# A change to a kernel

A Trainium2 kernel in Tile for eight cores. Each change is traced through the code before it is run; then its result is given, and at the end why.

## The inputs

From the reference program:

~~~python
D_MODEL = 1024
BATCH = 1
SEQ = 1024
DEPTH = 2
CHUNK = 64
LEFT_CHUNKS = 8
BAND_CHUNKS = LEFT_CHUNKS + 1
BAND = BAND_CHUNKS * CHUNK
HEAD_DIM = 64
MIX_WIDTH = D_MODEL
RWKV_WIDTH = MIX_WIDTH // 2
ATT_WIDTH = MIX_WIDTH - RWKV_WIDTH
RWKV_HEADS = RWKV_WIDTH // HEAD_DIM
ATT_HEADS = ATT_WIDTH // HEAD_DIM
DECAY_LORA = 64
AAA_LORA = 64
GATE_LORA = 128
RWKV_COLS = 3 * RWKV_WIDTH + DECAY_LORA + AAA_LORA + GATE_LORA
IN_COLS = RWKV_COLS + 3 * ATT_WIDTH
MAX_REL = 2 * CHUNK
CONV_WIDTH = 31
D_FF = 4 * D_MODEL
NORM_EPS = 1e-6
LN_EPS = 1e-5
GN_EPS = 64e-5
kernel_name = "rwkv7_chunkattn_conformer_hybrid"
~~~

The reference program's inputs, by name, type and shape, before any split over the cores:

~~~text
x: bfloat16 [1, 1024, 1024]
l0_norm_mix: bfloat16 [1024]
l0_w_in: bfloat16 [1024, 3328]
l0_shift_mu: bfloat16 [1792]
l0_w0: bfloat16 [512]
l0_w2: bfloat16 [64, 512]
l0_a0: bfloat16 [512]
l0_a2: bfloat16 [64, 512]
l0_g2: bfloat16 [128, 512]
l0_k_k: bfloat16 [512]
l0_k_a: bfloat16 [512]
l0_r_k: bfloat16 [512]
l0_lnx_w: bfloat16 [512]
l0_lnx_b: bfloat16 [512]
l0_rel_bias: bfloat16 [8, 257]
l0_w_out: bfloat16 [1024, 1024]
l0_norm_ffn: bfloat16 [1024]
l0_ffn_up: bfloat16 [1024, 4096]
l0_ffn_down: bfloat16 [4096, 1024]
l1_norm_mix: bfloat16 [1024]
l1_pw1: bfloat16 [1024, 2048]
l1_pw1_b: bfloat16 [2048]
l1_dw: bfloat16 [31, 1024]
l1_dw_b: bfloat16 [1024]
l1_ln_w: bfloat16 [1024]
l1_ln_b: bfloat16 [1024]
l1_pw2: bfloat16 [1024, 1024]
l1_pw2_b: bfloat16 [1024]
l1_norm_ffn: bfloat16 [1024]
l1_ffn_up: bfloat16 [1024, 4096]
l1_ffn_down: bfloat16 [4096, 1024]
final_norm: bfloat16 [1024]
~~~

## The kernel

This version passes the check below. Parts that the changes do not touch are left out, as marked.

~~~python
import math
import concourse.bass as bass
from concourse.libnrt import PhysicalAddress, get_dma_mask_from_physical, logical_to_physical_core_id
from concourse import mybir
F32 = mybir.dt.float32
BF = mybir.dt.bfloat16
ALU = mybir.AluOpType
ACTF = mybir.ActivationFunctionType
AX = mybir.AxisListType
PSUM = bass.MemoryType.PSUM
GROUP = [list(range(8))]
CORES = ("core_a", "core_b", "hbm")
T = 1024
D = 1024
P = 128
KT = 8
FF = 4096
def core_of(arm, rank):
    logical = arm.logical - arm.logical % 8 + rank
    return PhysicalAddress.from_phys(logical_to_physical_core_id(logical, arm.node_id_4), node_id=arm.node_id_4)
EPS = 1e-6
LN_EPS = 1e-5
GN_EPS = 64e-5
KAPPA = math.exp(-0.5)
NEG = -1e30
def input_shard_spec():
    c = CORES
    return {
        "l0_k_k": (c,),
        "l0_k_a": (c,),
        "l0_r_k": (c,),
        "l0_lnx_w": (c,),
        "l0_lnx_b": (c,),
        "l0_rel_bias": (c, None),
        "l1_dw": (None, c),
        "l1_dw_b": (c,),
    }
def kernel(tc, ins, outs):
    nc = tc.nc
    V, S, G, PE = nc.vector, nc.scalar, nc.gpsimd, nc.tensor
# ... lines 41 to 44 left out
    with contextlib.ExitStack() as top:
        cp = top.enter_context(tc.tile_pool(name="const", bufs=1))
        wp = top.enter_context(tc.tile_pool(name="wstream", bufs=4))
        mixer = contextlib.ExitStack()
        mp = mixer.enter_context(tc.tile_pool(name="mix", bufs=1))
        mp2 = mixer.enter_context(tc.tile_pool(name="mix2", bufs=2))
        lp = mixer.enter_context(tc.tile_pool(name="late", bufs=1))
        lp2 = mixer.enter_context(tc.tile_pool(name="late2", bufs=2))
        levels = contextlib.ExitStack()
        zp = levels.enter_context(tc.tile_pool(name="levels", bufs=1))
        early = contextlib.ExitStack()
        ep_ = early.enter_context(tc.tile_pool(name="early", bufs=1, side="right"))
        xtp = early.enter_context(tc.tile_pool(name="xtok", bufs=1, side="right"))
        ep2 = early.enter_context(tc.tile_pool(name="early2", bufs=2, side="right"))
        ppt = mixer.enter_context(tc.tile_pool(name="psT", bufs=4, space=PSUM))
        ppb = mixer.enter_context(tc.tile_pool(name="psB", bufs=1, space=PSUM))
        ppa = mixer.enter_context(tc.tile_pool(name="psA", bufs=1, space=PSUM))
        def bank(shape=(P, 512), dt=F32):
            return ppt.tile(list(shape), dt, name="bk", tag="t")
        def bankb(shape=(P, 512), dt=F32):
            return ppb.tile(list(shape), dt, name="bkb", tag="b")
        def banka(shape=(P, 512), dt=F32, tag="a"):
            return ppa.tile(list(shape), dt, name="bk" + tag, tag=tag)
        turn = [0]
        def banks(shape=(P, 512), dt=F32):
            turn[0] += 1
            return banka(shape, dt, tag="s" if turn[0] % 2 else "x")
        sync_dep = mybir.DependencyInfo(mybir.DependencyClass.Sync, mybir.DependencyReason.DATA)
        def behind(inst, first):
            tc.add_manual_dep(inst.ins, first.ins.name, sync_dep, reason="frees the queue for the exchange")
        S.preload_act_table_set("natural_log_exp_and_others")
        win = ep_.tile([P, KT, 640], BF, name="win")
# ... lines 77 to 79 left out
        prow = cp.tile([32, P], BF, name="prow")
        prm = cp.tile([P, 32], F32, name="prm")
        omp = cp.tile([P, 32], F32, name="omp")
        colix = {"g0": 0, "mu_l": 8, "mu_r": 10, "mu_k": 11, "mu_v": 12, "k_k": 13, "k_a": 14, "r_k": 15, "lnx_w": 16, "lnx_b": 17}
        mu = ins["l0_shift_mu"]
        w2p = ep_.tile([P, 512], BF, name="w2p")
        a2p = ep_.tile([P, 512], BF, name="a2p")
        g2 = ep_.tile([P, 512], BF, name="g2")
        V.memset(w2p[64:128, :], 0.0)
        V.memset(a2p[0:64, :], 0.0)
        Wz = zp.tile([P, 7, 2, 512], BF, name="Wz")
        def xload(t):
            if t < 7:
                xt = Wz[:, t, :, :].rearrange("p b c -> p (b c)")
            else:
                xt = xtp.tile([P, D], BF, name="xtok")[:]
            xts.append(xt)
            sync.dma_start(out=xt, in_=xsrc[:, t, :])
        zeros = cp.tile([P, P], BF, name="zeros")
        V.memset(zeros[:], 0.0)
        ident = cp.tile([P, P], BF, name="ident")
        G.memset(ident[:], 1.0)
        G.affine_select(out=ident[:], in_=ident[:], compare_op=ALU.is_equal, fill=0.0, base=0,
                        pattern=[[-1, P]], channel_multiplier=1)
        irep3 = ident[:].unsqueeze(1).broadcast_to([P, 4, P])
        def wload(i, off):
            sync.dma_start(out=win[:, :, i * 64 : (i + 1) * 64], in_=wsrc[:, :, bass.ds(pid * 64 + off, 64)])
        S.dma_start(out=prow[0:8, :], in_=ins["l0_norm_mix"].rearrange("(k p) -> k p", p=P))
# ... lines 108 to 120 left out
        prow2 = cp.tile([72, P], BF, name="prow2")
        lix = {}
        nrow = 0
        for nm, src, n in (
            ("g_f0", "l0_norm_ffn", 8),
            ("g_m1", "l1_norm_mix", 8),
            ("pw1_b", "l1_pw1_b", 16),
            ("ln_w", "l1_ln_w", 8),
            ("ln_b", "l1_ln_b", 8),
# ... lines 130 to 136 left out
        dwr = cp.tile([32, P], BF, name="dwr")
# ... lines 138 to 140 left out
        G.dma_start(out=prow[8:10, :], in_=mu[1536:1792].rearrange("(k p) -> k p", p=P))
        G.dma_start(out=w2p[64:65, :], in_=ins["l0_w0"].rearrange("(o d) -> o d", o=1))
        G.dma_start(out=a2p[0:1, :], in_=ins["l0_a0"].rearrange("(o d) -> o d", o=1))
        for h in range(2):
            G.dma_start(out=prow[10:13, 64 * h : 64 * h + 64], in_=muh[:, bass.ds(pid * 64, 64)])
        for nm in ("k_k", "k_a", "r_k", "lnx_w", "lnx_b"):
# ... lines 147 to 150 left out
        tbc = mp.tile([P, 2], BF, name="tbc")
        G.dma_start(out=tbc[:], in_=tb[0:1, 1:257].rearrange("o (b p) -> p (o b)", p=P))
        lastb = mp.tile([1, 1], BF, name="last")
        G.dma_start(out=lastb[:], in_=tb[0:1, 256:257])
        def pc(name, j=0):
            return prm[:, colix[name] + j : colix[name] + j + 1]
        def om(name, j=0):
            return omp[:, colix[name] + j : colix[name] + j + 1]
        epst = cp.tile([P, 3], F32, name="epst")
        for i, e in enumerate((EPS, GN_EPS, LN_EPS)):
            V.memset(epst[:, i : i + 1], e)
        xT = ep_.tile([P, KT, T + 1], BF, name="xT")
        G.memset(xT[:, :, 0:1], 0.0)
        def rsqrt(dst, src, i, pool, scale=1.0):
            sd = pool.tile(list(dst.shape), F32, name="lnv", tag="lnv%d" % dst.shape[-1])
            S.activation(sd[:], src, ACTF.Ln, bias=epst[:, i : i + 1], scale=scale)
            return S.activation(dst, sd[:], ACTF.Exp, scale=-0.5)
        thp = ep_.tile([P, P], BF, name="thp")
        xap = ep_.tile([P, P], BF, name="xap")
        sg = ep_.tile([P, P], BF, name="sg")
# ... lines 171 to 174 left out
        jrev = mp.tile([P, P], BF, name="jrev")
        V.memset(jrev[:], 1.0)
        G.affine_select(out=jrev[:], in_=jrev[:], compare_op=ALU.is_equal, fill=0.0, base=-(P - 1),
                        pattern=[[1, P]], channel_multiplier=1)
        blk1 = mp.tile([P, P], BF, name="blk1")
        V.memset(blk1[:], 0.0)
        blk64 = mp.tile([P, P], BF, name="blk64")
# ... lines 182 to 186 left out
        qT = mp.tile([P, T], BF, name="qT")
        kT = mp.tile([P, T], BF, name="kT")
        vat = mp.tile([P, 8, P], BF, name="vat")
# ... lines 190 to 192 left out
        smask = zp.tile([P, 512], BF, name="smask")
# ... lines 194 to 196 left out
        for i in range(3):
            pt = mp.tile([P, 513], BF, name=f"praw{i}")
            G.memset(pt[0:64, 0:1], 0.0)
            praws.append(pt)
        onesD = cp.tile([P, P], BF, name="onesD")
        G.memset(onesD[:], 1.0 / D)
        cblk = mp.tile([P, P], BF, name="cblk")
        V.tensor_sub(out=cblk[:], in0=ident[:], in1=blk64[:])
        i64 = mp.tile([P, 64], BF, name="i64")
        V.tensor_copy(out=i64[0:64, :], in_=ident[0:64, 0:64])
        V.tensor_copy(out=i64[64:128, :], in_=ident[64:128, 64:128])
        pg0 = cp.tile([P, 8], F32, name="pg0")
        pps = bank((P, 32), BF)
        PE.transpose(pps[:, 0:8], prow[0:8, :], ident[0:8, 0:8])
        V.tensor_copy(out=pg0[:], in_=pps[:, 0:8])
        pg0b = cp.tile([P, 8], BF, name="pg0b")
        V.tensor_copy(out=pg0b[:], in_=pps[:, 0:8])
        for kk in range(KT):
            G.tensor_scalar_mul(win[:, kk, 64:128], win[:, kk, 64:128], pg0[:, kk : kk + 1])
        sqj = ep_.tile([P, D], BF, name="sqj")
        ssx = ep_.tile([P, 8], F32, name="ssx")
        rsx = ep_.tile([P, 8], F32, name="rsx")
        warm = bankb()
        last = {}
        def x_stats(tp0):
            for t in (tp0, tp0 + 1):
                last["sq"] = S.activation(sqj[:], xts[t], ACTF.Square, accum_out=ssx[:, t : t + 1])
            rsqrt(rsx[:, tp0 : tp0 + 2], ssx[:, tp0 : tp0 + 2], 0, ep2, scale=1.0 / D)
            hxs = []
            for t in (tp0, tp0 + 1):
                hx = ep_.tile([P, D], BF, name=f"hx{t % 4}")
                last["hx"] = V.tensor_scalar_mul(hx[:], xts[t], rsx[:, t : t + 1])
                hxs.append(hx)
            return hxs
        def x_transpose(tp0, hxs):
            for t, hx in zip((tp0, tp0 + 1), hxs):
                tp = bank((P, KT, P), BF)
                for kk in range(KT):
                    tr = PE.transpose(tp[:, kk, :], hx[:, kk * P : (kk + 1) * P], ident[:])
                with tc.issue_after(tr.ins):
                    PE.matmul(warm[:], lhsT=zeros[:], rhs=qT[:, 0:512], start=True, stop=True)
                xdst = xT[:, :, 1 + t * P : 1 + (t + 1) * P]
                xevac = S.copy(out=xdst, in_=tp[:]) if t in (4, 6) else V.tensor_copy(out=xdst, in_=tp[:])
            return xevac
        hq = {0: x_stats(0)}
        for tp0 in range(0, KT, 2):
            if tp0 + 2 < KT:
                hq[tp0 + 2] = x_stats(tp0 + 2)
            if tp0 + 2 == KT:
                for kk in range(KT):
                    lw = win[:, kk, 384:640]
                    with tc.issue_after(last["sq" if kk < 4 else "hx"].ins):
                        if kk < 4:
                            S.mul(out=lw, in_=lw, mul=pg0[:, kk : kk + 1])
                        else:
                            V.tensor_scalar_mul(lw, lw, pg0[:, kk : kk + 1])
            xevac = x_transpose(tp0, hq[tp0])
        pps = bank((P, 32), BF)
        PE.transpose(pps[:, 0:18], prow[0:18, :], ident[0:18, 0:18])
        V.tensor_copy(out=prm[:, 0:18], in_=pps[:, 0:18])
        V.tensor_scalar(omp[:, 0:18], prm[:, 0:18], -1.0, 1.0, ALU.mult, ALU.add)
        pmask = mp.tile([P, 4, P], BF, name="pmask")
        for i, (val, strict) in enumerate(((-1.0, 1), (1.0, 0), (1.0, 1), (1.0, 0))):
            V.memset(pmask[:, i, :], val)
            G.affine_select(out=pmask[:, i, :], in_=pmask[:, i, :], compare_op=ALU.is_ge, fill=0.0,
                            base=-strict, pattern=[[1, P]], channel_multiplier=-1)
        lmask = zp.tile([P, 7, P], BF, name="lmask")
        def block_mask(lv, put):
            s = 1 << lv
            nb = P // (2 * s)
            view = lmask[:, lv, :].rearrange("p (b w) -> p b w", w=2 * s)[:, :, 0:s]
            put(G.memset(view, 1.0))
            G.affine_select(out=view, in_=view, compare_op=ALU.is_ge, fill=0.0, base=-s,
                            pattern=[[-2 * s, nb], [0, s]], channel_multiplier=1)
            return G.affine_select(out=view, in_=view, compare_op=ALU.is_ge, fill=0.0, base=2 * s - 1,
                                   pattern=[[2 * s, nb], [0, s]], channel_multiplier=-1)
        G.memset(lmask[:], 0.0)
        for lv in range(3):
            block_mask(lv, lambda inst: None)
        def project(i, after, ps=None, lo=0, hi=KT):
            if ps is None:
                ps = banks() if i == 2 else bank()
            with tc.issue_after(after.ins):
                for kk in range(lo, hi):
                    for h in range(2):
                        PE.matmul(ps[64 * h : 64 * h + 64, :], lhsT=win[:, kk, i * 64 : i * 64 + 64],
                                  rhs=xT[:, kk, 1 + 512 * h : 1 + 512 * h + 512], start=kk == 0, stop=kk == KT - 1,
                                  skip_group_check=True)
            return ps
        def project_k(lo, hi, after):
            with tc.issue_after(after.ins):
                for kk in range(lo, hi):
                    for h in range(2):
                        PE.matmul(k_ps[64 * h : 64 * h + 64, :], lhsT=win[:, kk, 64:128],
                                  rhs=xT[:, kk, 1 + 512 * h : 1 + 512 * h + 512], start=kk == 0, stop=kk == KT - 1,
                                  skip_group_check=True)
# ... lines 293 to 297 left out
        zwa = ep_.tile([P, 8, P], BF, name="zwa")
        zg = ep_.tile([64, 8, P], BF, name="zg")
        Zz = mp.tile([P, 3, 12, P], BF, name="Zz")
        tc.keep_in_program_order(S.preload_act_table_set("sigmoid_and_others"))
        for i in range(2):
            psl = bank()
            for kk in range(KT):
                loramm = PE.matmul(psl[:, 0 : P + 1], lhsT=win[:, kk, 384 + i * P : 384 + (i + 1) * P], rhs=xT[:, kk, bass.ds(pid * P, P + 1)],
                          start=kk == 0, stop=kk == KT - 1)
            ql = ep2.tile([P, P], F32, name="lq")
            with tc.issue_after(m1i.ins) if i else contextlib.nullcontext():
                V.tensor_scalar_mul(ql[:], psl[:, 0:P], pc("mu_l", i))
            m1 = ep2.tile([P, P], F32, name="lm")
            m1i = V.scalar_tensor_tensor(out=m1[:], in0=psl[:, 1 : P + 1], scalar=om("mu_l", i), in1=ql[:],
                                   op0=ALU.mult, op1=ALU.add)
            if i == 0:
                S.activation(thp[0:64, :], m1[0:64, :], ACTF.Tanh)
                V.tensor_copy(out=xap[64:128, :], in_=m1[64:128, :])
            else:
                S.activation(sg[:], m1[:], ACTF.Sigmoid)
        project_k(0, 2, loramm)
        for hb in range(2):
            sl = slice(4 * hb, 4 * hb + 4)
            zps = bank((P, 4, P))
            for i in range(4):
                s = 4 * hb + i
# ... lines 324 to 329 left out
        for hb in range(2):
            gps = bank((64, 4, P))
            for s in range(4):
                zgmm = PE.matmul(gps[:, s, :], lhsT=g2[:, (4 * hb + s) * 64 : (4 * hb + s + 1) * 64], rhs=sg[:], start=True, stop=True)
            zgcopy = V.tensor_copy(out=zg[:, 4 * hb : 4 * hb + 4, :], in_=gps[:])
        x0T = cp.tile([P, KT, P], BF, name="x0T")
        x0t = mp.tile([P, D], BF, name="x0t")
# ... lines 337 to 341 left out
        with tc.collective(replica_groups=GROUP, shared_outs=[Zz[:]], sems=3) as cc:
            for q, src in ((0, zwa[0:64]), (1, zwa[64:128]), (2, zg[:])):
                inc = 0
                for dst in (Zz[0:64, q, 4:12, :], Zz[64:128, q, 0:8, :]):
                    inc += cc.remote_dma_broadcast_einops(dst, src, remote_sem=cc.sems[q], rearrange="R p S t -> S p R t")
                if q == 2:
                    zflag = cp.tile([1, 8], BF, name="zflag")
                    gate_z = tc.keep_in_program_order(G.memset(zflag[:], 0.0))
                cc.wait_inc(cc.sems[q], inc, acquire=[Zz[:, q, :, :]])
        for lv in range(3, 7):
            lml = block_mask(lv, lambda inst: behind(inst, gate_z))
        def mix(i, nm, after=None):
            pt = praws[i]
            qm = mp2.tile([P, 512], BF, name="qm")
            mx = mp.tile([P, 512], BF, name=f"pmix{i}")
            with tc.issue_after(after.ins) if after is not None else contextlib.nullcontext():
                V.tensor_copy(out=pt[64:128, 0:1], in_=pt[0:64, 512:513])
                V.tensor_scalar_mul(qm[:], pt[:, 0:512], pc(nm))
                V.scalar_tensor_tensor(out=mx[:], in0=pt[:, 1:513], scalar=om(nm), in1=qm[:], op0=ALU.mult, op1=ALU.add)
            return mx
        project_k(2, KT, zgmm)
        kraw = S.copy(out=praws[1][:, 1:513], in_=k_ps[:])
        with tc.issue_after(kraw.ins):
            for kk in range(4):
                S.mul(out=win[:, kk, 192:384], in_=win[:, kk, 192:384], mul=pg0[:, kk : kk + 1])
        r_ps = project(0, zgmm)
        v_ps = project(2, zgmm, hi=4)
        km = mix(1, "mu_k")
        erow = mp.tile([1, 768], BF, name="erow")
        eps_ = banka((1, 256))
# ... lines 372 to 377 left out
        edram = nc.dram_tensor("edram", [1, 768], BF)
        sync.dma_start(out=edram[:, :], in_=erow[:])
        brev = mp.tile([P, 640], BF, name="brev")
# ... lines 381 to 383 left out
        yrecv = cp.tile([P, 8, P], BF, name="yrecv")
        ysend = mp.tile([P, 8, P], BF, name="ysend")
        def m3(t):
            return t[:].rearrange("p (m t) -> p m t", t=P)
        sig = Zz[:, 0, 4:8, :].rearrange("p a b -> p (a b)")
        ag = Zz[:, 1, 4:8, :].rearrange("p a b -> p (a b)")
        gg = Zz[:, 2, 4:8, :].rearrange("p a b -> p (a b)")
        kmk = zp.tile([P, 512], BF, name="kmk")
        kmki = V.tensor_scalar_mul(kmk[:], km[:], pc("k_k"))
        ksq = zp.tile([P, 512], BF, name="ksq")
        S.activation(ksq[:], kmk[:], ACTF.Square)
        kn_ps = bank()
        knmm = PE.matmul(kn_ps[:], lhsT=blk1[:], rhs=ksq[:], start=True, stop=True)
        kfl = zp.tile([P, 512], F32, name="kfl")
        kinv = zp.tile([P, 512], BF, name="kinv")
# ... lines 399 to 401 left out
        cum = zp.tile([P, 512], F32, name="cum")
        scan = V.tensor_tensor_scan(out=cum[:], data0=smask[:], data1=sig, initial=0.0, op0=ALU.mult, op1=ALU.add)
        with tc.issue_after(scan.ins):
            for lv in range(2):
                V.memset(Wz[:, lv, :, :].rearrange("p b c -> p (b c)"), 0.0)
        kkn = mp.tile([P, 512], BF, name="kkn")
        with tc.issue_after(scan.ins):
            V.scalar_tensor_tensor(out=kkn[:], in0=kinv[:], scalar=1e12, in1=kmk[:], op0=ALU.min, op1=ALU.mult)
        ep = mp.tile([P, 4, P + 1], BF, name="ep")
        G.memset(ep[:, :, 0:1], 1.0)
        cum3 = cum[:].rearrange("p (m t) -> p m t", t=P)
        em = mp.tile([P, 4, P], BF, name="em")
        pcf = mp.tile([P, 4], F32, name="pcf")
        with tc.issue_after(lnset.ins):
            S.activation(ep[:, :, 1 : P + 1], cum3, ACTF.Exp, scale=-KAPPA)
            S.activation(em[:], cum3, ACTF.Exp, scale=KAPPA)
            exps = S.activation(pcf[:].unsqueeze(2), cum3[:, :, P - 1 : P], ACTF.Exp, scale=-KAPPA)
        def project_qk(n, after):
            sl = slice(512 * n, 512 * n + 512)
            qk_ps = banka((P, 512), tag="s" if n else "a")
            with tc.issue_after(after.ins):
                for kk in range(KT):
                    PE.matmul(qk_ps[:, 0:512], lhsT=win[:, kk, 192:320], rhs=xT[:, kk, 1 + 512 * n : 1 + 512 * n + 512],
                              start=kk == 0, stop=kk == KT - 1)
            with tc.issue_after(exps.ins):
                S.mul(out=qT[0:64, sl], in_=qk_ps[0:64, 0:512], mul=0.125)
                S.copy(out=kT[0:64, sl], in_=qk_ps[64:128, 0:512])
        project(2, knmm, v_ps, 4)
        project_qk(0, knmm)
        with tc.issue_after(exps.ins):
            for i, ps in ((0, r_ps), (2, v_ps)):
                S.copy(out=praws[i][:, 1:513], in_=ps[:])
        ab = mp.tile([P, 512], BF, name="ab")
        V.tensor_tensor(out=ab[:], in0=kkn[:], in1=ag, op=ALU.mult)
        AR = mp.tile([P, 4, 2, P], BF, name="AR")
        V.tensor_tensor(out=AR[:, :, 0, :], in0=m3(kkn), in1=ep[:, :, 0:P], op=ALU.mult)
        Bh = mp.tile([P, 4, P], BF, name="Bh")
        bh = V.tensor_tensor(out=Bh[:], in0=m3(ab), in1=em[:], op=ALU.mult)
        with tc.issue_after(bh.ins):
            V.memset(brev[64:128, 576:640], NEG)
            V.memset(brev[0:64, 0:64], NEG)
        early.close()
        wp2 = top.enter_context(tc.tile_pool(name="wstream2", bufs=6, side="right", reuse_waits="tile"))
        chunks = {}
        wnext = [0]
        def wtile(b):
            i = wnext[0] % 15
            wnext[0] += 1
            pool = wp if i < 4 else wp2 if i < 10 else wp3 if i < 13 else wp4
            return pool.tile([P, 4096], BF, name="wchunk")[:].rearrange("p (a b) -> p a b", b=b)
        gates = [gate_z]
        def gate(inst):
            tc.add_manual_dep(inst.ins, gates[-1].ins.name, sync_dep, reason="exchange goes first")
        def wchunk(key, src, shape):
            v = wtile(shape[1])
            gate(sync.dma_start(out=v, in_=src))
            chunks[key] = v
# ... lines 459 to 492 left out
        for _ in range(10):
            next(weights)
        for lv in range(2, 7):
            with tc.issue_after(lml.ins):
                behind(G.memset(Wz[:, lv, :, :].rearrange("p b c -> p (b c)"), 0.0), bh)
        PL = zp.tile([P, 8, P], BF, name="PL")
        PW = lp.tile([P, 8, 3, P], BF, name="PW")
        for grp in range(2):
            sl = slice(64 * grp, 64 * grp + 64)
            ps = bank((P, 4, P))
            for m in range(4):
                plmm = PE.matmul(ps[:, m, :], lhsT=Bh[sl, m, :], rhs=AR[sl, m, 0, :], start=True, stop=True)
            V.tensor_tensor(out=PL[:, 4 * grp : 4 * grp + 4, :], in0=ps[:], in1=pmask[:, 0:1, :].broadcast_to([P, 4, P]), op=ALU.mult)
        def attend(a, first=bh):
            nk = min(5, a + 1)
            k0 = (a - nk + 1) * P
            j0 = (5 - nk) * P
            n = nk * P
            n1 = min(n, 512)
            sc = abank if a == 7 else banka((P, 512), tag="x" if a % 2 else "s")
            parts = [(sc[:, 0:n1], 0, n1)]
            nm = lp2.tile([P, 2], F32, name="nmax")
            with tc.issue_after(plmm.ins):
                PE.matmul(parts[0][0], lhsT=jrev[:], rhs=brev[:, j0 : j0 + n1], start=True, stop=False)
                PE.matmul(parts[0][0], lhsT=qT[:, a * P : (a + 1) * P], rhs=kT[:, k0 : k0 + n1], start=False, stop=True)
            with tc.issue_after(first.ins):
                V.tensor_reduce(out=nm[:, 0:1], in_=parts[0][0], axis=AX.X, op=ALU.max, negate=True)
            if n > 512:
                parts.append((far[:, a - 4, :], 512, n))
                V.tensor_tensor(out=nm[:, 0:1], in0=nm[:, 0:1], in1=fmax[:, a - 4 : a - 3], op=ALU.min)
            pr = lp2.tile([P, 640], BF, name="prob")
            sm = lp2.tile([P, 2], F32, name="psum_")
            with tc.issue_after(lnset.ins):
                for i, (ps, lo, hi) in enumerate(parts):
                    last["exp"] = S.activation(pr[:, lo:hi], ps, ACTF.Exp, bias=nm[:, 0:1], accum_out=sm[:, i : i + 1])
            rs = lp2.tile([P, 1], F32, name="prs")
            if n > 512:
                V.tensor_tensor(out=sm[:, 0:1], in0=sm[:, 0:1], in1=sm[:, 1:2], op=ALU.add)
            V.reciprocal(out=rs[:], in_=sm[:, 0:1])
            V.tensor_scalar_mul(pr[:, 0:n], pr[:, 0:n], rs[:])
            own = a > 4
            ptp = (sc if own else abank)[:, 0:320].bitcast(BF).rearrange("p (i t) -> p i t", t=P)
            ops = sc[:, 320:448] if own else abank[:, 0:128]
            for i in range(nk):
                PE.transpose(ptp[:, i, :], pr[:, i * P : (i + 1) * P], ident[:])
            pts = lp2.tile([P, 5, P], BF, name="probT")
            S.copy(out=pts[:, 0:nk, :], in_=ptp[:, 0:nk, :])
            for i in range(nk):
                last["pv"] = PE.matmul(ops, lhsT=vat[:, a - nk + 1 + i, :], rhs=pts[:, i, :], start=i == 0, stop=i == nk - 1)
            S.copy(out=ysend[64:128, a, :], in_=ops[64:128])
        def pair(c):
            h, m = divmod(c, 4)
            sl = slice(64 * h, 64 * h + 64)
            ps = banks((P, 3, P))
            PE.matmul(ps[:, 0, :], lhsT=Bh[sl, m, :], rhs=AR[sl, m, 1, :], start=True, stop=True)
            PE.matmul(ps[:, 1:3, :].rearrange("p a b -> p (a b)"), lhsT=Kh[sl, m, :],
                      rhs=AR[sl, m, :, :].rearrange("p a b -> p (a b)"), start=True, stop=True)
            V.tensor_tensor(out=PW[:, c, :, :], in0=ps[:], in1=pmask[:, 1:4, :], op=ALU.mult)
        Xn = lp.tile([P, 8, P], BF, name="Xn")
        Gx = lp.tile([P, 8, P], BF, name="Gx")
        Bt = lp.tile([P, 8, 64], BF, name="Bt")
        Kt = lp.tile([P, 8, 64], BF, name="Kt")
        st = []
        for grp in range(2):
            Ts = zp.tile([P, 4, P], BF, name=f"Ts{grp}")
            TTs = lp.tile([P, 4, P], BF, name=f"TTs{grp}")
            V.tensor_copy(out=Ts[:], in_=irep3)
            V.tensor_copy(out=TTs[:], in_=irep3)
            Tp = bank((P, 4, P))
            TTp = bank((P, 4, P))
            st.append((Ts, TTs, Tp, TTp))
        lastw = [None]
        def start_group(grp, after):
            with tc.issue_after(after.ins):
                for ps in st[grp][2:]:
                    PE.matmul(ps[:], lhsT=ident[:], rhs=irep3, start=True, stop=False, skip_group_check=True)
        Wp2 = bankb((P, 2, 4, 64))
        def level_mask(lv, grp):
            Ts = st[grp][0]
            s = 1 << lv
            for i in range(4):
                lastw[0] = PE.matmul(Wp2[:, grp, i, :].rearrange("p (b w) -> p b w", w=s), lhsT=PL[:, 4 * grp + i, :],
                          rhs=cols(Ts, i, 0, s), start=True, stop=True, skip_group_check=True)
            Wm = Wz[:, lv, grp, :].rearrange("p (i b w) -> p i b w", i=4, w=2 * s)[:, :, :, 0:s]
            msk = lmask[:, lv : lv + 1, :].broadcast_to([P, 4, P]).rearrange("p i (b w) -> p i b w", w=2 * s)[:, :, :, 0:s]
            return V.tensor_tensor(out=Wm, in0=Wp2[:, grp, :, :].rearrange("p i (b w) -> p i b w", w=s), in1=msk, op=ALU.mult)
        def cols(t, i, odd, s):
            return t[:, i, :].rearrange("p (b w) -> p b w", w=2 * s)[:, :, odd * s : odd * s + s]
        def half(t, odd, s):
            return t.rearrange("p i (b w) -> p (i b) w", w=2 * s)[:, :, odd * s : odd * s + s]
        def level_grow(lv, grp):
            Ts, TTs, Tp, TTp = st[grp]
            s = 1 << lv
            Wm = Wz[:, lv, grp, :].rearrange("p (i t) -> p i t", t=P)
            if lv < 6:
                for i in range(4):
                    PE.matmul(cols(Tp, i, 0, s), lhsT=TTs[:, i, :], rhs=cols(Wm, i, 0, s), start=False, stop=lv == 5,
                              skip_group_check=True)
            for i in range(4):
                PE.matmul(cols(TTp, i, 1, s), lhsT=Wm[:, i, :], rhs=cols(TTs, i, 1, s), start=False, stop=lv == 6,
                          skip_group_check=True)
            if lv < 6:
                S.copy(out=half(Ts[:], 0, s), in_=half(Tp[:], 0, s))
            S.copy(out=half(TTs[:], 1, s), in_=half(TTp[:], 1, s))
        start_group(0, plmm)
        level_mask(0, 0)
        start_group(1, lastw[0])
        mask0 = level_mask(0, 1)
        rm = mix(0, "mu_r", mask0)
        V.tensor_tensor(out=AR[:, :, 1, :], in0=m3(rm), in1=ep[:, :, 1 : P + 1], op=ALU.mult)
        t1 = lp2.tile([P, 512], BF, name="t1")
        with tc.issue_after(mask0.ins):
            V.tensor_scalar(t1[:], ag, pc("k_a"), om("k_a"), ALU.mult, ALU.add)
        k2 = lp.tile([P, 512], BF, name="k2")
        V.tensor_tensor(out=k2[:], in0=km[:], in1=t1[:], op=ALU.mult)
        Kh = lp.tile([P, 4, P], BF, name="Kh")
        V.tensor_tensor(out=Kh[:], in0=m3(k2), in1=em[:], op=ALU.mult)
        for lv in range(7):
            level_grow(lv, 0)
            if lv < 6:
                level_mask(lv + 1, 0)
            level_grow(lv, 1)
            if lv < 6:
                level_mask(lv + 1, 1)
        va_ps = banka((P, 8, 64))
        for t in range(8):
            with tc.issue_after(plmm.ins):
                for kk in range(KT):
                    PE.matmul(va_ps[:, t, :], lhsT=xT[:, kk, 1 + t * P : 1 + (t + 1) * P], rhs=win[:, kk, 320:384],
                              start=kk == 0, stop=kk == KT - 1)
        with tc.issue_after(exps.ins):
            S.copy(out=vat[:, :, 64:128], in_=va_ps[:])
        levels.close()
        wp3 = top.enter_context(tc.tile_pool(name="wstream3", bufs=3, side="right", reuse_waits="tile"))
        for _ in range(3):
            next(weights)
        abank = banka((P, 512))
        attend(0)
        attend(1)
        project_qk(1, plmm)
        vm = mix(2, "mu_v", mask0)
        vc_ps = banks((P, 4, P))
        for m in range(4):
            PE.matmul(vc_ps[:, m, :], lhsT=vm[:, m * P : (m + 1) * P], rhs=cblk[:], start=True, stop=True)
        Vc = mp.tile([P, 8, 64], BF, name="Vc")
        S.copy(out=Vc[:].rearrange("p (h m) c -> p m h c", h=2), in_=vc_ps[:].rearrange("p m (h c) -> p m h c", h=2))
        for c in range(4):
            pair(c)
        attend(2)
        attend(3)
        for c in range(4, 8):
            pair(c)
        for src, dst in ((AR[:, :, 0, :], Gx[:, :, 0:64]),):
            tp = banks((P, 4, P), BF)
            for m in range(4):
                PE.transpose(tp[:, m, :], src[:, m, :], ident[:])
            V.tensor_copy(out=dst.rearrange("p (h m) c -> p m h c", h=2), in_=tp[:].rearrange("p m (h c) -> p m h c", h=2))
        g2_ps = banks((P, 8, 64))
        for c in range(8):
            PE.matmul(g2_ps[:, c, :], lhsT=PW[:, c, 1, :], rhs=Vc[:, c, :], start=True, stop=True)
        V.tensor_copy(out=Gx[:, :, 64:128], in_=g2_ps[:])
        e2 = lp.tile([P, 4, P], BF, name="e2")
        behind(G.tensor_tensor(out=e2[:], in0=em[:], in1=ep[:, :, P : P + 1].broadcast_to([P, 4, P]), op=ALU.mult), bh)
        Bb = lp.tile([P, 4, P], BF, name="Bb")
        behind(G.tensor_tensor(out=Bb[:], in0=m3(ab), in1=e2[:], op=ALU.mult), bh)
        Kb = lp.tile([P, 4, P], BF, name="Kb")
        behind(G.tensor_tensor(out=Kb[:], in0=m3(k2), in1=e2[:], op=ALU.mult), bh)
        for src, dst in ((Bb[:], Bt[:]), (Kb[:], Kt[:])):
            tp = banks((P, 4, P), BF)
            for m in range(4):
                PE.transpose(tp[:, m, :], src[:, m, :], ident[:])
            V.tensor_copy(out=dst.rearrange("p (h m) c -> p m h c", h=2), in_=tp[:].rearrange("p m (h c) -> p m h c", h=2))
        diagP = lp.tile([P, 4, 64], F32, name="diagP")
        behind(G.tensor_tensor(out=diagP[:], in0=i64[:].unsqueeze(1).broadcast_to([P, 4, 64]),
                            in1=pcf[:].unsqueeze(2).broadcast_to([P, 4, 64]), op=ALU.mult), bh)
        far = bankb((P, 4, P))
        fmax = lp.tile([P, 4], F32, name="fmax")
        for a in range(4, 8):
            PE.matmul(far[:, a - 4, :], lhsT=jrev[:], rhs=brev[:, 512:640], start=True, stop=False)
            PE.matmul(far[:, a - 4, :], lhsT=qT[:, a * P : (a + 1) * P], rhs=kT[:, a * P : (a + 1) * P], start=False, stop=True)
        V.tensor_reduce(out=fmax[:], in_=far[:], axis=AX.X, op=ALU.max, negate=True)
        for grp in range(2):
            TTs = st[grp][1]
            xp = bank((P, 4, P))
            for i in range(4):
                PE.matmul(xp[:, i, :], lhsT=TTs[:, i, :], rhs=Gx[:, 4 * grp + i, :], start=True, stop=True)
            if grp:
                xneg = V.tensor_scalar_mul(Xn[:, 4 * grp : 4 * grp + 4, :], xp[:], -1.0)
            else:
                S.mul(out=Xn[:, 4 * grp : 4 * grp + 4, :], in_=xp[:], mul=-1.0)
        attend(4, xneg)
        attend(5, xneg)
        mt_ps = bank((P, 4, 64))
        n_ps = bank((P, 4, 64))
        for c in range(8):
            h, m = divmod(c, 4)
            PE.matmul(mt_ps[64 * h : 64 * h + 64, m, :], lhsT=Xn[:, c, 0:64], rhs=Bt[:, c, :], start=True, stop=True,
                      skip_group_check=True)
            if c < 7:
                h, m = divmod(c + 1, 4)
                o = n_ps[64 * h : 64 * h + 64, m, :]
                PE.matmul(o, lhsT=Bt[:, c, :], rhs=Xn[:, c, 64:128], start=True, stop=False, skip_group_check=True)
                PE.matmul(o, lhsT=Kt[:, c, :], rhs=Vc[:, c, :], start=False, stop=True, skip_group_check=True)
        MT = lp.tile([P, 4, 64], BF, name="MT")
        V.tensor_tensor(out=MT[:], in0=mt_ps[:], in1=diagP[:], op=ALU.add)
        Nf = lp.tile([P, 4, 64], F32, name="Nf")
        S.copy(out=Nf[0:64, 1:4, :], in_=n_ps[0:64, 1:4, :])
        S.copy(out=Nf[64:128, :, :], in_=n_ps[64:128, :, :])
        St = lp.tile([P, 4, 64], BF, name="St")
        V.tensor_copy(out=St[0:64, 1, :], in_=Nf[0:64, 1, :])
        q_ps = bank((P, 4, P))
        for c in range(8):
            h, m = divmod(c, 4)
            sl = slice(64 * h, 64 * h + 64)
            PE.matmul(q_ps[sl, m, :], lhsT=Xn[:, c, 0:64], rhs=PW[:, c, 0, :], start=True, stop=True, skip_group_check=True)
        Q = lp.tile([P, 4, P], BF, name="Q")
        V.tensor_tensor(out=Q[:], in0=q_ps[:], in1=AR[:, :, 1, :], op=ALU.add)
        ya = bank((P, 3, P))
        yb = bank((P, 1, P))
        PE.matmul(ya[:], lhsT=zeros[:], rhs=ident[:].unsqueeze(1).broadcast_to([P, 3, P]), start=True, stop=False, skip_group_check=True)
        PE.matmul(yb[:], lhsT=zeros[:], rhs=ident[:].unsqueeze(1), start=True, stop=False, skip_group_check=True)
        def yout(c):
            h, m = divmod(c, 4)
            return (ya[:, m, :] if m < 3 else yb[:, 0, :])[64 * h : 64 * h + 64]
        for c in range(8):
            PE.matmul(yout(c), lhsT=Xn[:, c, 64:128], rhs=PW[:, c, 0, :], start=False, stop=False, skip_group_check=True)
            PE.matmul(yout(c), lhsT=Vc[:, c, :], rhs=PW[:, c, 2, :], start=False, stop=c == 0, skip_group_check=True)
        for c in range(1, 8):
            h, m = divmod(c, 4)
            sl = slice(64 * h, 64 * h + 64)
            if c < 7:
                h2, m2 = divmod(c + 1, 4)
                sl2 = slice(64 * h2, 64 * h2 + 64)
                sp = bank((P, 64))
                PE.matmul(sp[sl2, :], lhsT=MT[sl, m, :], rhs=St[sl, m, :], start=True, stop=True)
                laststate = V.tensor_tensor(out=St[sl2, m2, :], in0=sp[sl2, :], in1=Nf[sl2, m2, :], op=ALU.add)
            PE.matmul(yout(c), lhsT=St[sl, m, :], rhs=Q[sl, m, :], start=False, stop=True, skip_group_check=True)
        for a in range(6, 8):
            attend(a, xneg)
        rkp = lp.tile([P, 512], BF, name="rkp")
        V.scalar_tensor_tensor(out=rkp[:], in0=rm[:], scalar=pc("r_k"), in1=k2[:], op0=ALU.mult, op1=ALU.mult)
        bon_ps = bank()
        PE.matmul(bon_ps[:], lhsT=blk1[:], rhs=rkp[:], start=True, stop=True)
        bv = lp.tile([P, 512], BF, name="bv")
        with tc.issue_after(laststate.ins):
            V.tensor_tensor(out=bv[:], in0=bon_ps[:], in1=vm[:], op=ALU.mult)
        wg = lp.tile([P, 512], BF, name="wg")
        behind(G.tensor_scalar_mul(wg[:], gg, pc("lnx_w")), bh)
        bg = lp.tile([P, 512], BF, name="bg")
        with tc.issue_after(laststate.ins):
            V.scalar_tensor_tensor(out=bg[:], in0=bv[:], scalar=pc("lnx_b"), in1=gg, op0=ALU.add, op1=ALU.mult)
        ysq = lp.tile([P, 512], BF, name="ysq")
        yw = lp.tile([P, 512], BF, name="yw")
        rg = lp.tile([P, 512], BF, name="rg")
        yn = lp.tile([P, 512], BF, name="yn")
        for y_ps, lo, hi in ((ya, 0, 384), (yb, 384, 512)):
            y2 = y_ps[:].rearrange("p a b -> p (a b)")
            with tc.issue_after(last["exp"].ins):
                S.activation(ysq[:, lo:hi], y2, ACTF.Square)
            var_ps = bank()
            PE.matmul(var_ps[:, lo:hi], lhsT=blk64[:], rhs=ysq[:, lo:hi], start=True, stop=True)
            V.tensor_tensor(out=yw[:, lo:hi], in0=y2, in1=wg[:, lo:hi], op=ALU.mult)
            rsqrt(rg[:, lo:hi], var_ps[:, lo:hi], 1, lp2)
            V.tensor_tensor(out=yn[:, lo:hi], in0=yw[:, lo:hi], in1=rg[:, lo:hi], op=ALU.mult)
            for h in range(2):
                sl = slice(64 * h, 64 * h + 64)
                o = ysend[0:64, 4 * h + lo // P : 4 * h + hi // P, :].rearrange("p a b -> p (a b)")
                V.tensor_tensor(out=o, in0=yn[sl, lo:hi], in1=bg[sl, lo:hi], op=ALU.add)
        prl = cp.tile([P, 72], F32, name="prl")
        pps = banks((P, 72), BF)
        with tc.issue_after(last["pv"].ins):
            PE.transpose(pps[:, 0:nrow], prow2[0:nrow, :], ident[0:nrow, 0:nrow])
        V.tensor_copy(out=prl[:, 0:nrow], in_=pps[:, 0:nrow])
        def pl(name, j=None):
            i, n = lix[name]
            if j is None:
                return prl[:, i : i + n]
            return prl[:, i + j : i + j + 1]
        dw_ps = banks((P, 4, 8))
        for s in range(4):
            for g in range(4):
# ... lines 774 to 776 left out
        dwc = cp.tile([P, 4, 8], F32, name="dwc")
        V.tensor_copy(out=dwc[:], in_=dw_ps[:])
        i32 = cp.tile([P, 32], BF, name="i32")
        for s in range(4):
            V.tensor_copy(out=i32[32 * s : 32 * s + 32, :], in_=ident[32 * s : 32 * s + 32, 32 * s : 32 * s + 32])
        tp = banks((P, KT, P), BF)
        with tc.issue_after(last["pv"].ins):
            for kk in range(KT):
                awake = PE.transpose(tp[:, kk, :], x0t[:, kk * P : (kk + 1) * P], ident[:])
        V.tensor_copy(out=x0T[:], in_=tp[:])
        idle = bank()
        with tc.issue_after(awake.ins):
            for _ in range(5):
                PE.matmul(idle[:], lhsT=zeros[:], rhs=brev[:, 0:512], start=True, stop=True)
        with tc.collective(replica_groups=GROUP, shared_outs=[yrecv[:]], sems=1) as cc:
            (s_y,) = cc.sems
            inc = cc.remote_dma_broadcast_einops(yrecv[:], ysend[:], remote_sem=s_y, rearrange="R p S t -> S p R t")
            yflag = cp.tile([1, 8], BF, name="yflag")
            gates.append(tc.keep_in_program_order(G.memset(yflag[:], 0.0)))
            cc.wait_inc(s_y, inc, acquire=[yrecv[:]])
        mixer.close()
        wp4 = top.enter_context(tc.tile_pool(name="wstream4", bufs=2, reuse_waits="tile"))
        for _ in range(15):
            next(weights)
        tp_ = top.enter_context(tc.tile_pool(name="tok", bufs=1))
        tp2 = top.enter_context(tc.tile_pool(name="tok2", bufs=2))
        pb = top.enter_context(tc.tile_pool(name="psT", bufs=4, space=PSUM))
        pu = top.enter_context(tc.tile_pool(name="psU", bufs=4, space=PSUM))
        gfin = tp_.tile([P, D], BF, name="gfin")
        G.dma_start(out=gfin[:], in_=ins["final_norm"].rearrange("(o d) -> o d", o=1).broadcast_to([P, D]))
        wconv = tp_.tile([P, 32, 32], BF, name="wconv")
# ... lines 808 to 813 left out
        identf = tp_.tile([P, P], F32, name="identf")
        V.tensor_copy(out=identf[:], in_=ident[:])
        vconv = tp_.tile([P, 4, 1056], BF, name="vconv")
# ... lines 817 to 820 left out
        def wide():
            return [pb.tile([P, 4, P], F32, name="wide") for _ in range(2)]
        def narrow():
            return pu.tile([P, 4, P], F32, name="narrow")
        def zero_fill(ps):
            for half in ps:
                PE.matmul(half[:].rearrange("p a b -> p (a b)"), lhsT=zeros[:], rhs=zfill[:],
                          start=True, stop=False, skip_group_check=True)
        zfill = cp.tile([P, 512], BF, name="zfill")
        behind(G.memset(zfill[:], 0.0), bh)
        def halves_last(n, last):
            order = [(k, d) for k in range(n - last) for d in range(KT)]
            for hb in range(2):
                order += [(k, d) for k in range(n - last, n) for d in range(4 * hb, 4 * hb + 4)]
            return order
        def bc_k(ap):
            return ap.unsqueeze(2).broadcast_to([P, KT, P])
        def mean_square_ps(sq):
            ps = narrow()
            for kk in range(KT):
                PE.matmul(ps[:, 0, :], lhsT=onesD[:], rhs=sq[:, kk, :], start=kk == 0, stop=kk == KT - 1)
            return ps
        lastrs = [None]
        def keep_awake(n, after):
            ps = narrow()
            with tc.issue_after(after.ins):
                for _ in range(n):
                    PE.matmul(ps[:].rearrange("p a b -> p (a b)"), lhsT=zeros[:], rhs=zfill[:], start=True, stop=True)
        def norm_in(xres, gname, tag):
            hg = tp_.tile([P, KT, P], BF, name="hg" + tag, tag="hg")
            sq = tp_.tile([P, KT, P], BF, name="sq" + tag, tag="sq")
            gb = pl(gname).unsqueeze(2)
            for hb in range(2):
                sl = slice(4 * hb, 4 * hb + 4)
                V.tensor_tensor(out=hg[:, sl, :], in0=xres[:, sl, :], in1=gb[:, sl, :].broadcast_to([P, 4, P]), op=ALU.mult)
                S.activation(sq[:, sl, :], xres[:, sl, :], ACTF.Square)
            ps = mean_square_ps(sq)
            rstd = tp_.tile([P, P], F32, name="rs" + tag)
            lastrs[0] = rsqrt(rstd[:], ps[:, 0, :], 0, tp2)
            return hg, rstd
        x1 = tp_.tile([P, KT, P], F32, name="x1", tag="xa")
        ps = wide()
# ... lines 863 to 869 left out
        def ffn_hidden(layer, hg, rstd, consume):
            for j in range(8):
# ... lines 872 to 877 left out
                rl = tp2.tile([P, 4, P], BF, name="rl")
                V.scalar_tensor_tensor(out=rl[:].rearrange("p a b -> p a b"), in0=ps[:], scalar=0.0,
                                       in1=rstd[:].unsqueeze(1).broadcast_to([P, 4, P]), op0=ALU.max, op1=ALU.mult)
                hid = tp_.tile([P, 4, P], BF, name=f"hid{j}")
# ... lines 882 to 884 left out
        yall = tp_.tile([P, 8, D], BF, name="yall")
# ... lines 886 to 888 left out
        ps = wide()
# ... lines 890 to 894 left out
        x2 = tp_.tile([P, KT, P], F32, name="x2", tag="xb")
# ... lines 896 to 899 left out
        usend = tp_.tile([P, KT, P], BF, name="usend")
        with tc.issue_after(lastrs[0].ins):
            sigset = tc.keep_in_program_order(S.preload_act_table_set("sigmoid_and_others"))
        for j in range(4):
# ... lines 904 to 909 left out
            zs = tp2.tile([P, 4, P], F32, name="zs")
# ... lines 911 to 913 left out
            for i in range(2):
                d = 2 * j + i
                gt = tp2.tile([P, P], F32, name="gt")
# ... lines 917 to 922 left out
        with tc.collective(replica_groups=GROUP, shared_outs=[vconv[:]], sems=1) as cc:
# ... lines 924 to 930 left out
            uflag = cp.tile([1, 8], BF, name="uflag")
# ... lines 932 to 934 left out
        x2b = tp_.tile([P, KT, P], F32, name="x2b", tag="xa")
        V.tensor_tensor(out=x2b[:], in0=x2[:], in1=bc_k(pl("pw2_b")), op=ALU.add)
        keep_awake(20, lastglu)
        csend = tp_.tile([P, 8, P], BF, name="csend")
# ... lines 939 to 947 left out
        crecv = tp_.tile([P, KT, P], BF, name="crecv")
        with tc.collective(replica_groups=GROUP, shared_outs=[crecv[:]], sems=1) as cc:
            (s_c,) = cc.sems
            inc = cc.remote_dma_broadcast_einops(crecv[:], csend[:], remote_sem=s_c, rearrange="R p S t -> S p R t")
            cflag = cp.tile([1, 8], BF, name="cflag")
# ... lines 953 to 956 left out
        csq = tp_.tile([P, KT, P], BF, name="csq")
        V.tensor_tensor(out=csq[:, 0:4, :], in0=crecv[:, 0:4, :], in1=crecv[:, 0:4, :], op=ALU.mult)
# ... lines 959 to 965 left out
        mean = tp_.tile([P, P], F32, name="mean")
        V.tensor_copy(out=mean[:], in_=st_ps[:, 0, :])
        meanb = tp_.tile([P, P], BF, name="meanb")
        V.tensor_copy(out=meanb[:], in_=mean[:])
        var = tp_.tile([P, P], F32, name="var")
        V.tensor_tensor(out=var[:], in0=mean[:], in1=mean[:], op=ALU.mult)
        V.tensor_tensor(out=var[:], in0=st_ps[:, 1, :], in1=var[:], op=ALU.subtract)
        V.tensor_scalar_max(var[:], var[:], 0.0)
        rln = tp_.tile([P, P], BF, name="rln")
# ... lines 975 to 978 left out
        cn = tp_.tile([P, KT, P], BF, name="cn")
        V.tensor_tensor(out=cn[:], in0=crecv[:], in1=meanb[:].unsqueeze(1).broadcast_to([P, KT, P]), op=ALU.subtract)
        act = tp_.tile([P, KT, P], BF, name="act")
# ... lines 982 to 989 left out
        ps = wide()
# ... lines 991 to 994 left out
        x3 = tp_.tile([P, KT, P], F32, name="x3", tag="xb")
# ... lines 996 to 1000 left out
        x3t = tp_.tile([P, KT, P], F32, name="x3t", tag="xa")
# ... lines 1002 to 1009 left out
        x4 = tp_.tile([P, D], F32, name="x4", tag="xb")
        junk = tp_.tile([P, D], BF, name="junk")
        ss = tp_.tile([P, 3], F32, name="ss")
        rs = tp_.tile([P, 1], F32, name="rs")
# ... lines 1014 to 1026 left out
        yo = tp_.tile([P, D], BF, name="yo")
        V.tensor_scalar_mul(yo[:, 0:512], x4[:, 0:512], rs[:])
        S.mul(out=yo[:, 512:1024], in_=x4[:, 512:1024], mul=rs[:])
# ... lines 1030 to 1050 left out
~~~

## The check

Each version is built for the chip and then run in the instruction-level simulator with its race detector on. The run must end, and the outputs must be finite and agree with the reference within bounds. A version can fail by a data race, a semaphore race, a deadlock, NaN or inf, wrong values, a read of memory that it has not written, or a refusal by the build. The simulator fills memory that was never written with NaN and refuses most reads of bytes that still belong to an earlier tile. Tile gives a tile its slot at its first write; tiles of one tag take their slots in the order in which the code first writes them, while other ready work may be reordered; a deadlock over slots is found when the kernel is built.

## Change 1, to the kernel above

~~~diff
--- before.py
+++ after.py
@@ -350,14 +350,14 @@
                 cc.wait_inc(cc.sems[q], inc, acquire=[Zz[:, q, :, :]])
         for lv in range(3, 7):
             lml = block_mask(lv, lambda inst: behind(inst, gate_z))
-        def mix(i, nm, after=None):
+        def mix(i, nm, after=None, eng=V):
             pt = praws[i]
             qm = mp2.tile([P, 512], BF, name="qm")
             mx = mp.tile([P, 512], BF, name=f"pmix{i}")
             with tc.issue_after(after.ins) if after is not None else contextlib.nullcontext():
-                V.tensor_copy(out=pt[64:128, 0:1], in_=pt[0:64, 512:513])
-                V.tensor_scalar_mul(qm[:], pt[:, 0:512], pc(nm))
-                V.scalar_tensor_tensor(out=mx[:], in0=pt[:, 1:513], scalar=om(nm), in1=qm[:], op0=ALU.mult, op1=ALU.add)
+                eng.tensor_copy(out=pt[64:128, 0:1], in_=pt[0:64, 512:513])
+                eng.tensor_scalar_mul(qm[:], pt[:, 0:512], pc(nm))
+                eng.scalar_tensor_tensor(out=mx[:], in0=pt[:, 1:513], scalar=om(nm), in1=qm[:], op0=ALU.mult, op1=ALU.add)
             return mx
         project_k(2, KT, zgmm)
         kraw = S.copy(out=praws[1][:, 1:513], in_=k_ps[:])
@@ -547,7 +547,13 @@
             PE.matmul(ps[:, 0, :], lhsT=Bh[sl, m, :], rhs=AR[sl, m, 1, :], start=True, stop=True)
             PE.matmul(ps[:, 1:3, :].rearrange("p a b -> p (a b)"), lhsT=Kh[sl, m, :],
                       rhs=AR[sl, m, :, :].rearrange("p a b -> p (a b)"), start=True, stop=True)
-            V.tensor_tensor(out=PW[:, c, :, :], in0=ps[:], in1=pmask[:, 1:4, :], op=ALU.mult)
+            if c < 4:
+                with tc.issue_after(masks[3 + c // 2].ins):
+                    V.tensor_tensor(out=PW[:, c, :, :], in0=ps[:], in1=pmask[:, 1:4, :], op=ALU.mult)
+            else:
+                raw = lp2.tile([P, 3, P], BF, name="pairs")
+                S.copy(out=raw[:], in_=ps[:])
+                G.tensor_tensor(out=PW[:, c, :, :], in0=raw[:], in1=pmask[:, 1:4, :], op=ALU.mult)
         Xn = lp.tile([P, 8, P], BF, name="Xn")
         Gx = lp.tile([P, 8, P], BF, name="Gx")
         Bt = lp.tile([P, 8, 64], BF, name="Bt")
@@ -598,22 +604,24 @@
         level_mask(0, 0)
         start_group(1, lastw[0])
         mask0 = level_mask(0, 1)
-        rm = mix(0, "mu_r", mask0)
-        V.tensor_tensor(out=AR[:, :, 1, :], in0=m3(rm), in1=ep[:, :, 1 : P + 1], op=ALU.mult)
-        t1 = lp2.tile([P, 512], BF, name="t1")
-        with tc.issue_after(mask0.ins):
-            V.tensor_scalar(t1[:], ag, pc("k_a"), om("k_a"), ALU.mult, ALU.add)
-        k2 = lp.tile([P, 512], BF, name="k2")
-        V.tensor_tensor(out=k2[:], in0=km[:], in1=t1[:], op=ALU.mult)
-        Kh = lp.tile([P, 4, P], BF, name="Kh")
-        V.tensor_tensor(out=Kh[:], in0=m3(k2), in1=em[:], op=ALU.mult)
+        masks = [mask0]
         for lv in range(7):
             level_grow(lv, 0)
             if lv < 6:
                 level_mask(lv + 1, 0)
             level_grow(lv, 1)
             if lv < 6:
-                level_mask(lv + 1, 1)
+                masks.append(level_mask(lv + 1, 1))
+        t1 = lp2.tile([P, 512], BF, name="t1")
+        k2 = lp.tile([P, 512], BF, name="k2")
+        with tc.issue_after(masks[0].ins):
+            V.tensor_scalar(t1[:], ag, pc("k_a"), om("k_a"), ALU.mult, ALU.add)
+            V.tensor_tensor(out=k2[:], in0=km[:], in1=t1[:], op=ALU.mult)
+        rm = mix(0, "mu_r", masks[1])
+        Kh = lp.tile([P, 4, P], BF, name="Kh")
+        with tc.issue_after(masks[2].ins):
+            V.tensor_tensor(out=AR[:, :, 1, :], in0=m3(rm), in1=ep[:, :, 1 : P + 1], op=ALU.mult)
+            V.tensor_tensor(out=Kh[:], in0=m3(k2), in1=em[:], op=ALU.mult)
         va_ps = banka((P, 8, 64))
         for t in range(8):
             with tc.issue_after(plmm.ins):
@@ -630,24 +638,22 @@
         attend(0)
         attend(1)
         project_qk(1, plmm)
-        vm = mix(2, "mu_v", mask0)
+        vm = mix(2, "mu_v", lml, G)
         vc_ps = banks((P, 4, P))
         for m in range(4):
             PE.matmul(vc_ps[:, m, :], lhsT=vm[:, m * P : (m + 1) * P], rhs=cblk[:], start=True, stop=True)
         Vc = mp.tile([P, 8, 64], BF, name="Vc")
         S.copy(out=Vc[:].rearrange("p (h m) c -> p m h c", h=2), in_=vc_ps[:].rearrange("p m (h c) -> p m h c", h=2))
-        for c in range(4):
+        for c in range(8):
             pair(c)
         attend(2)
         attend(3)
-        for c in range(4, 8):
-            pair(c)
         for src, dst in ((AR[:, :, 0, :], Gx[:, :, 0:64]),):
-            tp = banks((P, 4, P), BF)
+            tp = bank((P, 4, P), BF)
             for m in range(4):
                 PE.transpose(tp[:, m, :], src[:, m, :], ident[:])
             V.tensor_copy(out=dst.rearrange("p (h m) c -> p m h c", h=2), in_=tp[:].rearrange("p m (h c) -> p m h c", h=2))
-        g2_ps = banks((P, 8, 64))
+        g2_ps = bank((P, 8, 64))
         for c in range(8):
             PE.matmul(g2_ps[:, c, :], lhsT=PW[:, c, 1, :], rhs=Vc[:, c, :], start=True, stop=True)
         V.tensor_copy(out=Gx[:, :, 64:128], in_=g2_ps[:])
@@ -658,7 +664,7 @@
         Kb = lp.tile([P, 4, P], BF, name="Kb")
         behind(G.tensor_tensor(out=Kb[:], in0=m3(k2), in1=e2[:], op=ALU.mult), bh)
         for src, dst in ((Bb[:], Bt[:]), (Kb[:], Kt[:])):
-            tp = banks((P, 4, P), BF)
+            tp = bank((P, 4, P), BF)
             for m in range(4):
                 PE.transpose(tp[:, m, :], src[:, m, :], ident[:])
             V.tensor_copy(out=dst.rearrange("p (h m) c -> p m h c", h=2), in_=tp[:].rearrange("p m (h c) -> p m h c", h=2))
@@ -680,8 +686,8 @@
                 xneg = V.tensor_scalar_mul(Xn[:, 4 * grp : 4 * grp + 4, :], xp[:], -1.0)
             else:
                 S.mul(out=Xn[:, 4 * grp : 4 * grp + 4, :], in_=xp[:], mul=-1.0)
-        attend(4, xneg)
-        attend(5, xneg)
+        attend(4)
+        attend(5)
         mt_ps = bank((P, 4, 64))
         n_ps = bank((P, 4, 64))
         for c in range(8):
@@ -730,7 +736,7 @@
         for a in range(6, 8):
             attend(a, xneg)
         rkp = lp.tile([P, 512], BF, name="rkp")
-        V.scalar_tensor_tensor(out=rkp[:], in0=rm[:], scalar=pc("r_k"), in1=k2[:], op0=ALU.mult, op1=ALU.mult)
+        G.scalar_tensor_tensor(out=rkp[:], in0=rm[:], scalar=pc("r_k"), in1=k2[:], op0=ALU.mult, op1=ALU.mult)
         bon_ps = bank()
         PE.matmul(bon_ps[:], lhsT=blk1[:], rhs=rkp[:], start=True, stop=True)
         bv = lp.tile([P, 512], BF, name="bv")
~~~

### Trace

1. Hunks in order.
 - `mix` gains `eng=V`: `praws[i]`, `qm` (pool `mix2`, 2 slots), `pmix{i}`.
 - `pair`: for c < 4 VectorE evacuates under `masks[3 + c // 2]`. For c ≥ 4 it becomes S copy to a new `raw` tile (`lp2`, tag `pairs`), then a G multiply.
 - `rm`, AR half 1, `t1`, `k2` and `Kh` move behind the level loop; `masks` collects seven handles.
 - `vm` goes to G behind `lml`; the eight pairs run before `attend(2)`.
 - Four evacuation tiles move from `banks` (tags s/x) to `bank` (tag t).
 - `attend(4)` and `attend(5)` lose `xneg`.
 - `rkp` goes to G.

2. Does `masks` have the needed entries? It starts as `[mask0]`. Trips lv = 0, 1, ..., 5 append `level_mask(lv + 1, 1)`, and lv = 6 appends nothing, giving indices 0 to 6. The pairs ask for 3, 3, 4, 4; the moved block asks for 0, 1, 2. Each handle is a VectorE instruction, matching the instructions traced in those blocks. Closed.

3. Are moved values written before their first reads?
 - `k2` and `Kh` are made before `pair(0)`; the closure finds `Kh` at call time.
 - `AR[:, :, 1, :]` is read by `pair` and by Q. The `PL` matmuls read only `AR[sl, m, 0, :]`, and that half keeps its place.
 - `level_grow` and `level_mask` read Wz, lmask, Ts, TTs and PL, none of which are moved.
 - `t1` reads `ag` (Zz in `mp`), `km` is in `mp`, and `em` is in `mp`.

 Every writer still precedes its reader, so RAW tracking orders them.

4. Does `levels.close()` free something a moved read needs? The pool holds Wz, PL, Ts, lmask, `kmk`, `cum` and others. The moved instructions read `cp`, `mp`, `mp2`, `lp` and `lp2` tiles, and stand before the close anyway. The uses of `masks` and `lml` afterwards are ordering edges and touch no bytes.

5. Could those edges form a cycle? The `masks[4]` edge makes the evacuation of pair 2 wait for level 4 of group 1. That level needs Tp/TTp (tag t), Wp2 (tag b), S copies and G memsets of Wz, which need `lml` and `bh`. None wait for a pair bank, `vm` or an attend tile. `Kh` waits for `masks[2]`, while the levels do not read Kh. The graph runs one way.

6. Slots of tags s and x, one each. Before, `attend(2)` (s) and `attend(3)` (x) stood between pairs 3 and 4; now all eight pairs precede them. Each pair tile is released by its V or S read. Pair c uses alternating tags, so pair 2 waits for pair 0's evacuation, which waits only for `masks[3]`. Pair 7 waits for pair 5's copy to `raw`. `attend(2)` then waits for the last pair on s. Four `banks` calls became `bank`, an even number, so later parity is unchanged. No holder needs a later tile.

7. Tag t, four slots. Tp0, TTp0, Tp1 and TTp1 fill it during the levels. The next first writes are now Gx's transpose, `g2_ps`, and the Bb and Kb transposes, then the two `xp`. The first four can take the slots of the level tiles as these are released: Tp after its lv = 5 copy, TTp after its lv = 6 copy. Does anything in the levels need Gx? No: Gx feeds only `xp`. The four new tiles are each read once by V and released. `g2_ps` needs PW for all c, so it needs pairs 4 to 7 on G, whose inputs use s/x. The later holders `ya` and `yb` leave two slots for `sp`, as before. Closed. Sizes: [P, 4, P] BF is 1024 bytes and [P, 8, 64] F32 is 2048 bytes, each within one bank.

8. The `raw` ring: [P, 3, P] BF is 768 bytes, two slots. c = 4 and 5 take both; c = 6 writes after the G read of c = 4; c = 7 after that of c = 5. G reads `raw` and `pmask` and writes PW, all in SBUF; the PSUM read is on S. The Trainium skill's PSUM page forbids GpSimd any PSUM operand, and none is given. The extra BF rounding precedes a multiply by 1 or 0 (`pmask` slots 1 to 3) into a BF output, so the value is the same.

9. SBUF growth is 2 × 768 = 1536 bytes in `lp2`. A rough sum of the printed pools, with early and levels open, is near 199 KiB against about 208 KiB; some tiles are left out, so the total cannot be closed, but growth is small.

10. `mix(2, "mu_v", lml, G)`. `praws[2]` is filled by an S copy under `exps`, and G's three instructions read SBUF with `pc`/`om` columns in `prm`/`omp`, also SBUF. `pt[64:128, 0:1]` is copied from partitions 0 to 63, then read by two G instructions. The Trainium skill's GPSIMD page warns that consecutive Pool instructions are no barrier between the Q7 cores, so a different core may write column 0. Does anything order them? The dependence is a plain RAW inside tiles, and Tile emits the semaphore for it; no critical section disables tracking. The memset of `pt[0:64, 0:1]` is earlier and disjoint from the copy.

11. `qm` order: mix 1, mix 0, mix 2, the same as before. Mix 2 reuses mix 1's slot, whose readers are on V; the writer is on G, and slot release orders the two engines.

12. `G.scalar_tensor_tensor` is new on G, for `pmix2` and `rkp`. Its operands are BF SBUF tensors and an F32 [P, 1] pointer. The Trainium skill does not say that Pool lacks this form, nor lists it; this remains an open build risk.

13. `attend(4)` and `attend(5)` with `first=bh`: `fmax` and `far` are data dependencies, and `far` reuses Wp2's slot after the last level mask. Removing `xneg` drops only a queue preference. `abank` is shared, but its reads and writes remain tracked. In `attend(5)`, `own` puts ptp in `sc` after its score reads, a tracked WAR.

14. Weighing: no cycle, stale read or PSUM misuse follows from the lines. The riskiest new access is G's read of `pt[:, 0:512]` after G's shifted copy, closed by the tracked RAW dependency. The remaining doubt is acceptance of the new Pool instruction. The forecast is that the version passes.

Verdict before the run: it passes the check (chance of passing: 76 in 100).

### Result

The version was refused by the build.

~~~text
ValueError: I-1052: Engine Pool is invalid for TensorScalarPtr instruction. Must be DVE. A scalar_tensor_tensor runs only on the Vector engine (DVE), and the compiler refuses the program. Use nc.vector.scalar_tensor_tensor
~~~

## Trying a fix

Step 12 left this open as a build risk. I-1052 names Pool and TensorScalarPtr: `eng.scalar_tensor_tensor` with `eng=G` for `vm`, and `G.scalar_tensor_tensor` for `rkp`, both request the form reserved for DVE. The message does not say which came first; both return to `V`.

~~~diff
--- before.py
+++ after.py
@@ -358,5 +358,5 @@
                 eng.tensor_copy(out=pt[64:128, 0:1], in_=pt[0:64, 512:513])
                 eng.tensor_scalar_mul(qm[:], pt[:, 0:512], pc(nm))
-                eng.scalar_tensor_tensor(out=mx[:], in0=pt[:, 1:513], scalar=om(nm), in1=qm[:], op0=ALU.mult, op1=ALU.add)
+                V.scalar_tensor_tensor(out=mx[:], in0=pt[:, 1:513], scalar=om(nm), in1=qm[:], op0=ALU.mult, op1=ALU.add)
             return mx
         project_k(2, KT, zgmm)
@@ -737,5 +737,5 @@
             attend(a, xneg)
         rkp = lp.tile([P, 512], BF, name="rkp")
-        G.scalar_tensor_tensor(out=rkp[:], in0=rm[:], scalar=pc("r_k"), in1=k2[:], op0=ALU.mult, op1=ALU.mult)
+        V.scalar_tensor_tensor(out=rkp[:], in0=rm[:], scalar=pc("r_k"), in1=k2[:], op0=ALU.mult, op1=ALU.mult)
         bon_ps = bank()
         PE.matmul(bon_ps[:], lhsT=blk1[:], rhs=rkp[:], start=True, stop=True)
~~~

No printed Pool instruction keeps the refused form, while the shift copy and the `qm` product of `vm` stay on Pool. VectorE then reads `qm` across engines, a dependence that Tile tracks. No tile, slot or rounding is added by the patch. The remaining risk is a second fault that the refusal hid, such as the Pool copy from partitions 0 to 63 into 64 to 127, the 1536 bytes of `pairs`, or the new slot order. Chance of passing: 79 in 100.

The patched version passed the check.

The run confirms that the build takes both fused instructions on `V` and that no second fault showed in the check; the patched version was not run on a chip. The patch cures the fault. It gives up part of the change: `rkp` and the last combine of `vm` are VectorE work again, while the shift copy and the `qm` product stay on Pool. Neither hunk was tested alone. No further printed line needs mending.

## Why change 1 failed

The rule that decides the case comes from the build's message: `scalar_tensor_tensor` is a form for the Vector engine alone. Before change 1, `mix` had no `eng` parameter and both lines read `V.scalar_tensor_tensor`, so the choice of engine protected them. The operands in SBUF, which step 12 checked, do not make the form legal on Pool.

On a chip. The build refuses this version, so no program exists and nothing reaches a chip.

The trace in hindsight. Step 12 reached the right instruction and stopped: "this remains an open build risk". It checked dtype and memory, but left the engine's right to the instruction undecided, and step 14 then named a different access as the riskiest.

The printed code gave a hint, not proof. Before the change every printed `scalar_tensor_tensor` is on `V`, while the printed lines give `G` memset, affine_select, `tensor_tensor`, `tensor_scalar_mul` and DMA starts. A kernel that moves spare work to Pool, and in no printed line this form, is a reason to weigh the risk above an ordering edge.

Step 10 also misses: column 0 of `pt` is read by one later instruction, the `tensor_scalar_mul` over `pt[:, 0:512]`; the fused one reads `pt[:, 1:513]`. Step 6 says that the evacuation of pair 0 waits only for `masks[3]`; it also waits for the matmuls of pair 0, which read `Kh` and so stand behind `masks[2]`. The sum near 199 KiB in step 9 was given without its terms, although tiles are left out. The conclusions of steps 5 to 7, that no cycle or slot deadlock arises, are borne out by the patched version, which keeps those edges and tiles and passes.

To carry over. When a change moves an instruction to another engine, through a parameter such as `eng` too, check that the engine takes that very instruction: `scalar_tensor_tensor` is Vector only, while `tensor_tensor` and `tensor_scalar_mul` are used on Pool here.
